# A change to a kernel

A Trainium2 kernel in raw Bass. Each change is traced through the code before it is run; then its result is given, and at the end why.

## The inputs

From the reference program:

~~~python
D_MODEL = 1024
BATCH = 1
SEQ = 512
DEPTH = 2
GRID_W = 64
CTX_LEN = 256
EPS = 1e-6
F32 = jnp.float32
HEAD_DIM = 64
GROUP_W = D_MODEL // 2
D_FF = 256 * ((8 * D_MODEL // 3 + 255) // 256)
N_MOD = 9
NA_HEADS = GROUP_W // HEAD_DIM
NA_WIN_R = 8
NA_WIN_C = 16
NA_QBLK = 16
NA_STRIP = NA_QBLK + NA_WIN_C
SSD_HEADS = GROUP_W // HEAD_DIM
SSD_P = HEAD_DIM
SSD_GROUPS = 2
SSD_STATE = 128
SSD_CONV = 4
SSD_CHUNK = 128
SSD_CONV_CH = GROUP_W + 2 * SSD_GROUPS * SSD_STATE
LRU_W = GROUP_W
LRU_BLOCKS = LRU_W // HEAD_DIM
LRU_BS = LRU_W // LRU_BLOCKS
LRU_CONV = 4
LRU_C = 8.0
DIFF_HEADS = GROUP_W // (2 * HEAD_DIM)
DIFF_QBLK = 128
ROPE_BASE = 10000.0
AB_SPLITS = (GROUP_W, GROUP_W, GROUP_W, GROUP_W, SSD_CONV_CH, 2 * SSD_HEADS)
AB_IN = sum(AB_SPLITS)
CD_SPLITS = (LRU_W, LRU_W, GROUP_W, GROUP_W, GROUP_W)
CD_IN = sum(CD_SPLITS)
kernel_name = 'hybrid_na_ssd_rglru_diffattn_prefix_dit'
~~~

The reference program's inputs, by name, type and shape:

~~~text
x: float32 [1, 512, 1024]
c: float32 [1, 1024]
ctx: float32 [1, 256, 1024]
c_ctx: float32 [1024]
w_mod: float32 [2, 1024, 9216]
b_mod: float32 [2, 9216]
norm_g: float32 [2, 3, 1024]
ffn_w1: float32 [2, 2, 1024, 2816]
ffn_w3: float32 [2, 2, 1024, 2816]
ffn_w2: float32 [2, 2, 2816, 1024]
ab_w_in: float32 [1, 1024, 3088]
ab_w_out: float32 [1, 1024, 1024]
na_q_g: float32 [1, 64]
na_k_g: float32 [1, 64]
na_rpb: float32 [1, 8, 15, 31]
ssd_conv_w: float32 [1, 4, 1024]
ssd_conv_b: float32 [1, 1024]
ssd_dt_bias: float32 [1, 2, 8]
ssd_a_log: float32 [1, 2, 8]
ssd_d: float32 [1, 8]
ssd_norm_g: float32 [1, 512]
cd_w_in: float32 [1, 1024, 2560]
cd_w_out: float32 [1, 1024, 1024]
lru_conv_w: float32 [1, 4, 512]
lru_conv_b: float32 [1, 512]
lru_wa: float32 [1, 2, 8, 64, 64]
lru_ba: float32 [1, 2, 512]
lru_wx: float32 [1, 2, 8, 64, 64]
lru_bx: float32 [1, 2, 512]
lru_lambda: float32 [1, 2, 512]
diff_q_g: float32 [1, 64]
diff_k_g: float32 [1, 64]
diff_lambda: float32 [1, 4, 64]
diff_subln_g: float32 [1, 128]
~~~

## The kernel

This version passes the check below. Parts that the changes do not touch are left out, as marked.

~~~python
from contextlib import ExitStack
import numpy as np
import concourse.bass as bass
import concourse.mybir as mybir
from concourse.alu_op_type import AluOpType as ALU
F32 = mybir.dt.float32
F32R = mybir.dt.float32r
ACT = mybir.ActivationFunctionType
AX = mybir.AxisListType
P = 128
D = 1024
NLAT, NCTX = 512, 256
# ... lines 13 to 60 left out
def build(nc, dr):
    ctx = ExitStack()
    with ctx:
# ... lines 64 to 115 left out
        cv = at("cv", [P, 8, T], w); w += 8 * T
# ... lines 117 to 143 left out
        SET = (TB, SQ)
        sL = [[at(f"sL{s}{d}", [P, 512], SET[s] + 512 * d) for d in range(2)] for s in range(2)]
        sE = [[at(f"sE{s}{d}", [P, 512], SET[s] + 1024 + 512 * d) for d in range(2)] for s in range(2)]
        sE.append([at(f"sE2{d}", [P, 512], SET[d] + 2048) for d in range(2)])
# ... lines 148 to 185 left out
        wdt, wdh, wdl = small("wdt", [P, P]), small("wdh", [P, P], F32R), small("wdl", [P, P], F32R)
        TH = [P, NT, 16]
        dtu, dte, dts, dt2, dtp, dt, dA, ea = (small(n, TH) for n in ("dtu", "dte", "dts", "dt2", "dtp", "dt", "dA", "ea"))
        lnd, lag = dtu, dts
        dAr = at("dAr", [P, 2, 2, 64], FREE)
        acs, tm, dend = (small(n, TH) for n in ("acs", "tm", "dend"))
        cdec = dte
        banks = ctx.enter_context(nc.psum_tensor("banks", [P, 4096], F32))
        G = [banks[:, 1024 * s:1024 * s + 1024] for s in range(2)]
        NP, B67 = banks[:, 2048:3072], banks[:, 3072:4096]
        SC = [banks[:, 1536 * q:1536 * q + 1536] for q in range(2)]
        B6, B7 = B67[:, 0:512], B67[:, 512:1024]
        def sem(name):
            return ctx.enter_context(nc.semaphore(name))
        par_landed, con_landed, x_landed, out_stored = sem("par_landed"), sem("con_landed"), sem("x_landed"), sem("out_stored")
        raw_landed = [sem("raw_landed0"), sem("raw_landed1")]
        hi_done, lo_done, mm_done = sem("hi_done"), sem("lo_done"), sem("mm_done")
        psum_free = [sem("psum_free0"), sem("psum_free1")]
        h_hi, h_ready = sem("h_hi"), sem("h_ready")
        mini_landed = [sem(f"mini_landed{q}") for q in range(len(MINI_GROUPS))]
        gmini_landed = sem("gmini_landed")
        mini_mm, mini_dot = sem("mini_mm"), sem("mini_dot")
        mod_landed = [sem(f"mod_landed{j}") for j in range(3)]
        mod_dot, mod_prod, mod_sum = sem("mod_dot"), sem("mod_prod"), sem("mod_sum")
        scb0_landed, scb0_ready, scb_landed, scb_ready = (sem("scb0_landed"), sem("scb0_ready"), sem("scb_landed"),
                                                          sem("scb_ready"))
        sc_ready, eps_set, prep_done = sem("sc_ready"), sem("eps_set"), sem("prep_done")
        sq_done, ssq_acc, norm_sum, act_chain, rstd_ready = (sem("sq_done"), sem("ssq_acc"), sem("norm_sum"),
                                                             sem("act_chain"), sem("rstd_ready"))
        u_scaled, u_hi, u_ready, u_read, u_gate = (sem(n) for n in ("u_scaled", "u_hi", "u_ready", "u_read", "u_gate"))
        v_ready, xn_hi, xn_ready, pad_set, gate_set = (sem(n) for n in ("v_ready", "xn_hi", "xn_ready", "pad_set", "gate_set"))
        fw[0] = FREE
        t1b = [small(f"t1b{s}", [P, NLAT]) for s in range(2)]
        junk = small("junk", [P, P])
        coef = small("coef", [P, 8, 8])
        dl = small("dl", [P, 8])
        dg = small("dg", [P, 4])
        st2 = small("st2", [P, 4, 8])
        hsq, hrs = small("hsq", [P, 3, 16]), small("hrs", [P, 16])
        qg2 = small("qg2", [P, 2])
        fw[0] = FREE
        onq = [at(f"onq{s}", [P, 512], SQ + 2048 + 512 * s) for s in range(2)]
        onq += [small(f"onq{s + 2}", [P, 512]) for s in range(2)]
        wdt_landed, wdt_hi, wdt_lo, dt_mm, dt_copied, dt_turned, dt_abs, dt_act, dt_set, dve_chain = (
            sem(n) for n in ("wdt_landed", "wdt_hi", "wdt_lo", "dt_mm", "dt_copied", "dt_turned", "dt_abs", "dt_act", "dt_set", "dve_chain"))
        sql_set, kq_sq, kq_sum, kq_ln, kq_rs, kq_done = (sem(n) for n in ("sql_set", "kq_sq", "kq_sum", "kq_ln", "kq_rs", "kq_done"))
        pad_zero, conv_tap, conv_done, cv_ready = (sem(n) for n in ("pad_zero", "conv_tap", "conv_done", "cv_ready"))
        rb_landed, mask_landed, bm_zero, bm_ready = (sem(n) for n in ("rb_landed", "mask_landed", "bm_zero", "bm_ready"))
        vst_ready = sem("vst_ready")
        vt_done, vs_ready, s_done, nmax_ready, p_ready, pn_ready, tr_done, pt_ready, pv_done, inv_ready = (
            sem(n) for n in ("vt_done", "vs_ready", "s_done", "nmax_ready", "p_ready", "pn_ready", "tr_done", "pt_ready",
                             "pv_done", "inv_ready"))
        cat_hi, na_cat = sem("cat_hi"), sem("na_cat")
        tk_done, tk_ready, acs_mm, tm_set, dend_set, dw_set, xw_ready, st_mm, hm_set, h_set = (
            sem(n) for n in ("tk_done", "tk_ready", "acs_mm", "tm_set", "dend_set", "dw_set", "xw_ready",
                             "st_mm", "hm_set", "h_set"))
        r_mm, late_mm, l_ready, e_ready, m_ready, c_ready, y_mm, y_read, gz_done = (
            sem(n) for n in ("r_mm", "late_mm", "l_ready", "e_ready", "m_ready", "c_ready", "y_mm", "y_read", "gz_done"))
        cum_set, gsq_done, gn_sum, gn_rs, vg_ready, gcat_hi, ssd_cat = (
            sem(n) for n in ("cum_set", "gsq_done", "gn_sum", "gn_rs", "vg_ready", "gcat_hi", "ssd_cat"))
        names = ("rope_landed lruw_landed coef_exp coef_set dl_set dl_exp dlam_set dg_set v2_done v2_ready rope_mm "
                 "t1_ready t2_set rope_done gate_mm gate_sig lru_a lru_t lru_a2 lru_m lru_ix lru_q lru_b scan_c scan_l "
                 "lru_h lru_o lru_hi cd_cat s2_done max2_ready p2_ready w_done tr2_done wt_ready pv2_done "
                 "ss_ready rr_ready onr_done on_done oq_done s2_bank oq_hi cd_cat2")
        (rope_landed, lruw_landed, coef_exp, coef_set, dl_set, dl_exp, dlam_set, dg_set, v2_done, v2_ready, rope_mm,
         t1_ready, t2_set, rope_done, gate_mm, gate_sig, lru_a, lru_t, lru_a2, lru_m, lru_ix, lru_q, lru_b, scan_c, scan_l,
         lru_h, lru_o, lru_hi, cd_cat, s2_done, max2_ready, p2_ready, w_done, tr2_done, wt_ready, pv2_done,
         ss_ready, rr_ready, onr_done, on_done, oq_done, s2_bank, oq_hi, cd_cat2) = (sem(n) for n in names.split())
        CD, CDO = BASE["cd_in"], BASE["cd_out"]
        NA2 = 16
        GATES_IN = {4: 0, 7: 1, 9: 2, 11: 3}
        SUM_AT = {(10, 3): 0, (12, 0): 1, (14, 4): 2, (15, 4): 3, (16, 2): 4, (17, 2): 5, (18, 2): 6, (19, 1): 7}
        SWAP_AT = {(12, 4): 0, (13, 5): 1, (15, 7): 2, (16, 6): 3, (17, 6): 4, (18, 6): 5, (19, 6): 6}
        TURN_AT = {(19, 4): 0}
# ... lines 260 to 265 stand in the diff
            return ap.rearrange("p (r w) -> p r w", w=GRID_W)[:, :, c0:c0 + width]
        def vtile(g):
            return vsa[:, g, :] if g < 6 else vsb[:, g - 6, :]
        def heads(col, n, width):
            return col.unsqueeze(2).to_broadcast([P, n, width])
        def group(j):
            return [j in g for g in MINI_GROUPS].index(True)
        IN_PLACE = (1, 3, 4)
        LATE_UP = (2, 3, 5)
        FIRST_TILE = {1: BASE["ab_in"], 2: BASE["ffn1"], 3: BASE["ffn2"], 4: BASE["cd_in"], 5: BASE["ffn3"]}
        def unnormed(n):
            return (hxh, hxl) if n in (2, 5) else (uxh, uxl)
        def shift(n):
            c0 = (n // 3) * NMT + 3 * KC * (n % 3)
            return M[:, c0:c0 + KC, :]
        def late_tokens(buf, ns):
            e = NLAT if ns == T else NLAT // 2
            return ((buf[:, 0:e], 0, e), (buf[:, 512:512 + ns - e], e, ns))
        def by_block(ap):
            return ap.rearrange("p (j h t) -> p j h t", h=2, t=P)
        def from_banks(buf, a, b):
            banks = buf[:].rearrange("p (h q) -> p h q", h=2)[:, :, 0:T // 2]
            return banks.rearrange("p h (j t) -> p j h t", t=P)[:, a // (2 * P):b // (2 * P)]
        block = ctx.enter_context(nc.Block())
        @block.sync
        def _(sp):
            def load(t, slot, src, nk):
                if not (isinstance(t, int) and t < 2):
                    sp.wait_ge(lo_done, t - 1)
                sp.dma_start(raw[slot][:, 0:nk * P], src).then_inc(raw_landed[slot], 16)
            def load_tiles(base, count, dram, nk, row0=0):
                with sp.Fori(0, count // 2) as i:
                    for s in range(2):
                        src = dram[bass.ds(i * 2 + (row0 + s), 1)].rearrange("a p n -> (a p) n")
                        if base == 0:
                            sp.wait_ge(lo_done, i * 2 + (s + 1))
                            src = dram[bass.ds(i * 2 + (row0 + s + 2), 1)].rearrange("a p n -> (a p) n")
                            sp.dma_start(raw[s][:, 0:nk * P], src).then_inc(raw_landed[s], 16)
                        else:
                            load(i * 2 + (base + s), s, src, nk)
            def load_ffn(f, base):
                for h in range(2):
                    b = base + h * (UP + DOWN)
                    r = (f * 2 + h) * UP
                    if b == 0:
                        load_tiles(0, UP - 2, dr["w13"], KC, r)
                    else:
                        load_tiles(b, UP, dr["w13"], KC, r)
                    load_tiles(b + UP, DOWN, dr["w2"], FH, (f * 2 + h) * DOWN)
            sp.dma_start(par[:], dr["par"]).then_inc(par_landed, 16)
            sp.dma_start(scb0[:], dr["ccb"]).then_inc(scb0_landed, 16)
            sp.dma_start(x[:], dr["x"]).then_inc(x_landed, 16)
            for j in range(2 * KC):
                src = dr["wmk"][PE_MINI.index(j)] if j in PE_MINI else dr["wmn"][j]
                sp.dma_start(mini[j][:], src).then_inc(mini_landed[group(j)], 16)
                if j == KC:
                    sp.dma_start(con[:], dr["con"]).then_inc(con_landed, 16)
                if j in (10, 12):
                    s = j // 2 - 5
                    sp.dma_start(raw[s][:, 0:D], dr["w13"][s]).then_inc(raw_landed[s], 16)
            for s in range(2):
                sp.dma_start(gmini[s][:], dr["wmn"][16 + 4 * s:20 + 4 * s].rearrange("t p n -> p t n")).then_inc(gmini_landed, 16)
            sp.dma_start(wdt[:], dr["wdt"]).then_inc(wdt_landed, 16)
            load_ffn(0, BASE["ffn0"])
            load_tiles(AB, AB_IN_T, dr["abin"], KC)
            sp.wait_ge(kq_done, 8)
            for r in range(ROWS):
                base = dr["rpb"]
                src = bass.AP(tensor=base.tensor, offset=RPB_PAD + (7 - r) * RPB_ROW - 1,
                              ap=[[RPB_LEN, 16], [RPB_HEAD, 8], [1, RPB_RUN]])
                sp.dma_start(rb[16 * r:16 * r + 16, :, :], src).then_inc(rb_landed, 16)
            sp.wait_ge(cv_ready, 8)
            sp.dma_start(namask[:], dr["mask"]).then_inc(mask_landed, 16)
            load_tiles(ABO, AB_OUT_T, dr["about"], KC)
# ... lines 340 to 358 left out
        def _(pe):
# ... lines 360 to 400 left out
            def gemm_staggered(t, segs, n, lag=3):
                gsegs = HALVES if segs is SEGS else segs
                for i in range(KC + lag):
                    for s, k in ((0, i), (1, i - lag)):
                        if not 0 <= k < KC:
                            continue
# ... lines 407 to 564 left out
                    mm.then_inc(pv_done, 1)
                pe.wait_ge(kq_done, 8)
                for p in range(NPR + 2):
                    if p < NPR:
                        scores(p)
                    if 0 <= p - 1 < NPR:
                        turn(2 * p - 2)
                    if 0 <= p - 2 < NPR:
                        values(p - 2)
                    if 0 <= p - 1 < NPR:
                        turn(2 * p - 1)
            def ssd_pe():
                pe.wait_ge(cv_ready, 8)
                for q in range(9):
                    if q < 2:
                        pe.wait_ge(vs_ready, 10)
                    else:
                        pe.wait_ge(tk_ready, q - 1)
                    for c in range(4):
                        tt = q if q < 6 else 2 * (q - 6) + c // 2
                        src = cv[:, c if q < 6 else 4 + c % 2, P * tt:P * tt + P]
                        mm = pe.transpose((B6, B7)[q % 2][:, P * c:P * c + P], src, cst("ident"))
                    mm.then_inc(tk_done, 1)
                pe.wait_ge(dt_set, 1)
                pe.wait_ge(na_cat, NPR)
                aout = NP[:, 0:96].rearrange("p (t c) -> p t c", c=16)
                pe.matmul(aout[:, :, 0:8], cst("trif"), dA[:, :, 0:8], start=True, stop=True)
                pe.matmul(aout[:, :, 8:16], cst("trib"), dA[:, :, 8:16], start=True, stop=True)
                pe.matmul(NP[:, 512:608], cst("ones"), dA[:].rearrange("p t c -> p (t c)"), start=True, stop=True
                          ).then_inc(acs_mm, 1)
                pe.wait_ge(dt_set, 2)
                pe.wait_ge(p_ready, NU)
                for d in range(2):
                    pe.matmul(G[0][:, 512 * d:512 * d + 512], dAr[:, d].rearrange("p q k -> p (q k)"),
                              cst(("trif", "trib")[d]).unsqueeze(1).to_broadcast([P, 4, P]), start=True, stop=True).then_inc(acs_mm, 1)
                def group_sum(tt):
                    pe.wait_ge(gsq_done, tt + 1)
                    for c in range(4):
                        mm = pe.matmul((B6, B7)[tt % 2][:, P * (1 + tt // 2):P * (2 + tt // 2)], cst("ones"),
                                       sqg[tt % 2][:, P * c:P * c + P], start=(c == 0), stop=(c == 3))
                    mm.then_inc(gn_sum, 1)
                half = [0, 0]
                def attention_half(s, n):
                    if half[s] == 0:
                        weights_ready(ABO + s, s, ABO // 2)
                        pe.wait_ge(l_ready, 22 + 2 * s)
                    for k in range(half[s], half[s] + n):
                        gemm_step(s, k, KC, xh, xl, HALVES)
                    half[s] += n
                def prep_y(u):
                    tt, g, st = u // 2, u % 2, u % 2
                    if u < 2:
                        if u == 0:
                            pe.wait_ge(tk_ready, 9)
                            pe.wait_ge(cum_set, 2)
                        else:
                            pe.wait_ge(pt_ready, NU)
                    else:
                        pe.wait_ge(l_ready, 2 * (u - 1))
                        pe.wait_ge(m_ready, 2 * (u - 1))
                    if u in SUMS_AT:
                        group_sum(SUMS_AT[u])
                    tk = slice(P * tt, P * tt + P)
                    pe.matmul((B6, B7)[st][:, 0:P], cv[:, 4 + g, tk], cv[:, 6 + g, tk], start=True, stop=True)
                    for d in range(2):
                        pe.matmul(G[st][:, 512 * d:512 * d + 512], pick[:, u:u + 1].to_broadcast([P, P]), cum[d][:],
                                  start=True, stop=True).then_inc(r_mm, 1)
                def late_only(u):
                    for d in range(2):
                        pe.wait_ge(e_ready, 2 * u + d + 1)
                        bank = G[u % 2][:, 512 * d:512 * d + 512]
                        pe.matmul(bank, identr[:], early[:, d, :].unsqueeze(1).to_broadcast([P, 4, P]), start=True, stop=False)
                        pe.matmul(bank, pick[:, u:u + 1].to_broadcast([P, P]), cum[d][:], start=False, stop=True).then_inc(late_mm, 1)
                def y(u):
                    tt, g, st = u // 2, u % 2, u % 2
                    pe.wait_ge(m_ready, 2 * (u + 1))
                    pe.wait_ge(c_ready, 2 * (u + 1))
                    if u == 0:
                        pe.wait_ge(h_set, 10)
                    if g == 0 and tt >= 2:
                        pe.wait_ge(y_read, tt - 1)
                    for hh_ in range(4):
                        h = 4 * g + hh_
                        o = NP[64 * (h % 2):64 * (h % 2) + 64, 512 * (tt % 2) + P * (h // 2):512 * (tt % 2) + P * (h // 2) + P]
                        terms = [(xst[:, tt, 64 * h:64 * h + 64], sL[st][d]) for d in range(2)]
                        for d in range(2):
                            pos = (FWD_SEQ, BWD_SEQ)[d].index(tt)
                            if pos:
                                terms.append((hst[d][pos - 1][:, 64 * h:64 * h + 64], sE[u % 3][d]))
                        for q, (lh, rh_) in enumerate(terms):
                            mm = pe.matmul(o, lh, rh_[:, P * hh_:P * hh_ + P], start=(q == 0), stop=(q == len(terms) - 1))
                    mm.then_inc(y_mm, 1)
                pe.wait_ge(tk_ready, 9)
                pe.wait_ge(dend_set, 2)
                for s in range(5):
                    for d in range(2):
                        e = 2 * s + d
                        tt = (FWD_SEQ, BWD_SEQ)[d][s]
                        pe.wait_ge(xw_ready, e + 1)
                        if s:
                            pe.wait_ge(h_set, e - 1)
                        for g in range(2):
                            mm = pe.matmul(NP[:, 512 * d + 256 * g:512 * d + 256 * g + 256],
                                           bst[:, tt, P * g:P * g + P], xw[e % 2][:, 256 * g:256 * g + 256],
                                           start=True, stop=True)
                        mm.then_inc(st_mm, 1)
                        if e == 5:
                            prep_y(0)
                        if e == 7:
                            late_only(0)
                        if e == 8:
                            prep_y(1)
                late_only(1)
                for u in range(11):
                    if u + 2 < 12:
                        prep_y(u + 2)
                    y(u)
                    if u + 2 < 12:
                        late_only(u + 2)
                attention_half(0, 3)
                group_sum(2)
                y(11)
                group_sum(3)
                attention_half(0, 1)
                group_sum(4)
                attention_half(1, 4)
                group_sum(5)
            def ab_out_pe():
                for k in range(4, KC):
                    pe.wait_ge(ssd_cat, k - 3)
                    for s in range(2):
                        mm = gemm_step(s, k, KC, xh, xl, HALVES)
                        if k == KC - 1:
                            mm.then_inc(mm_done, 1)
                for c in range(2, AB_OUT_T):
                    gemm(ABO + c, c % 2, (ABO + c) // 2, KC, xh, xl, HALVES)
            def ab_pe():
                ab_in_pe()
                na_pe()
                ssd_pe()
                ab_out_pe()
            def gates(p_, d):
                e = 2 * p_ + d
                if e == 0:
                    pe.wait_ge(lruw_landed, 96)
                pe.wait_ge(cv_ready, 8 + p_ + 1)
                if e == 6:
                    pe.wait_ge(kq_ln, 8 + 1)
                for g in range(2):
                    if e:
                        pe.wait_ge(gate_sig, 2 * (e - 1) + g + 1)
                    m = 8 * g + 4 * d + p_
                    for a, b, _s in SEGS:
                        mm = pe.matmul((NP, B67)[g][:, a:b], lruw[m // 3][:, m % 3 * P:m % 3 * P + P], xc[:, p_, a:b],
# ... lines 719 to 883 left out
        def _(act):
# ... lines 885 to 1031 left out
            def ab_in_act():
# ... lines 1033 to 1041 left out
                def silu_conv(i):
                    act.wait_ge(conv_done, i + 1)
                    for a, e, o in ((0, NLAT, 0), (NLAT, T, 3)):
                        ins = act.activation(cv[:, i, a:e], cb[i % 2][:, a + o:e + o], ACT.Silu,
# ... lines 1046 to 1124 left out
            def ssd_act():
# ... lines 1126 to 1138 left out
                for u in range(12):
# ... lines 1140 to 1143 left out
                    for d in range(2):
                        act.wait_ge(r_mm, 2 * u + d + 1)
                        act.activation(sE[u % 3][d][:], G[st][:, 512 * d:512 * d + 512], ACT.Exp).then_inc(e_ready, 1)
# ... lines 1147 to 1385 left out
        def _(dve):
# ... lines 1387 to 1405 left out
            def bias_mods(n):
                c = slice((n // 3) * NMT + 3 * KC * (n % 3), (n // 3) * NMT + 3 * KC * (n % 3) + 3 * KC)
                chain(dve.tensor_tensor(M[:, c, :], M[:, c, :], pr("bmod")[:, c].unsqueeze(2).to_broadcast([P, 3 * KC, 2]),
# ... lines 1409 to 1509 left out
            def prep(n):
# ... lines 1511 to 1515 left out
                g = pr("normg")[:, 8 * n:8 * n + 8].unsqueeze(2).to_broadcast([P, KC, 2])
# ... lines 1517 to 1525 left out
            def gate_dots(i):
# ... lines 1527 to 1535 left out
                if i == 3:
                    chain(dve.tensor_tensor(M[:, 16:24, :], M[:, 16:24, :],
                                            pr("bmod")[:, 16:24].unsqueeze(2).to_broadcast([P, KC, 2]), ALU.add))
# ... lines 1539 to 1593 left out
            def ab_in_dve():
# ... lines 1595 to 1617 left out
                for c in range(2, AB_IN_T):
# ... lines 1619 to 1645 left out
                    if c == 12:
                        dve.wait_ge(dt_turned, 1)
                        bias = pr("dtb").unsqueeze(1).to_broadcast([P, NT, 16])
# ... lines 1649 to 1654 left out
                    if c == 20:
# ... lines 1656 to 1658 left out
                        ab_ = ea[:, 0, :].unsqueeze(1).to_broadcast([P, NT, 16])
# ... lines 1660 to 1697 left out
                    st = nst[:, u % 4, :]
                    nw = 1 if u < 32 else 2
                    dve.wait_ge(p_ready, u + 1)
                    dve.reciprocal(st[:, 4:4 + nw], st[:, 2:2 + nw]).then_inc(inv_ready, 1)
                    dve.wait_ge(inv_ready, u + 1)
                    for w_ in range(nw):
                        r = slice(0, 512) if nw == 1 else slice(256 * w_, 256 * w_ + 256)
                        ins = dve.tensor_scalar(nsP[u % 2][:, r], nsP[u % 2][:, r], st[:, 4 + w_:5 + w_], None, ALU.mult)
                    ins.then_inc(pn_ready, 1)
                def out_lo(p):
                    dve.wait_ge(cat_hi, p + 1)
                    dve.tensor_tensor(cat_view(xl, p), out_bank(p), cat_view(xh, p).bitcast(F32), ALU.subtract
                                      ).then_inc(na_cat, 1)
                for p in range(NPR + 3):
                    for s in range(2):
                        if p < NPR:
                            biased_max(2 * p + s)
                        if 0 <= 2 * p - 1 + s < NU:
                            normalise(2 * p - 1 + s)
                    if 0 <= p - 3 < NPR:
                        out_lo(p - 3)
            def ssd_dve():
                dve.wait_ge(acs_mm, 1)
                chain(dve.tensor_copy(acs[:].rearrange("p t c -> p (t c)"), NP[:, 0:96]))
                dve.tensor_tensor(tm[:].rearrange("p t c -> p (t c)"), NP[:, 512:608], acs[:].rearrange("p t c -> p (t c)"),
                                  ALU.subtract).then_inc(tm_set, 1)
                dve.wait_ge(dt_act, 3)
                chain(dve.tensor_tensor(lag[:], lnd[:], acs[:], ALU.subtract))
                dve.wait_ge(dend_set, 2)
                dve.tensor_tensor(dend[:], dend[:], dt[:], ALU.mult).then_inc(dw_set, 1)
                for d in range(2):
                    dve.wait_ge(acs_mm, d + 2)
                    bank = G[0][:, 512 * d:512 * d + 512].rearrange("p (h i) -> p h i", h=4)
                    dst, full = (ap.rearrange("p (h i) -> p h i", h=4) for ap in (cum[d][:], cumf[d][:]))
                    dve.tensor_tensor(dst, bank, own_block.unsqueeze(2).to_broadcast([P, 4, P]), ALU.mult)
                    chain(dve.tensor_tensor(full[64:128], bank[64:128], own_block[64:128].unsqueeze(2).to_broadcast([64, 4, P]), ALU.mult))
                    dve.tensor_tensor(cum[d][64:128], cumf[d][64:128], cum[d][64:128].bitcast(F32), ALU.subtract
                                      ).then_inc(cum_set, 1)
                for s in range(5):
                    for d in range(2):
                        e = 2 * s + d
                        tt = (FWD_SEQ, BWD_SEQ)[d][s]
                        if s:
                            if e > 2:
                                dve.wait_ge(h_set, e)
                            dve.wait_ge(h_set, e - 1)
                            dve.tensor_tensor(hm[:].rearrange("p (h q) -> p h q", q=64),
                                              hst[d][s - 1].rearrange("p (h q) -> p h q", q=64),
                                              heads(cdec[:, tt, 8 * d:8 * d + 8], 8, 64), ALU.mult).then_inc(hm_set, 1)
                            dve.wait_ge(hm_set, e - 1)
                        dve.wait_ge(st_mm, e + 1)
                        bank = NP[:, 512 * d:512 * d + 512]
                        if s:
                            dve.tensor_tensor(hst[d][s], hm[:], bank, ALU.add).then_inc(h_set, 1)
                        else:
                            dve.tensor_copy(hst[d][s], bank).then_inc(h_set, 1)
                def weights(u):
                    tt, g, st = u // 2, u % 2, u % 2
                    v3 = lambda ap: ap.rearrange("p (h i) -> p h i", h=4)
                    dve.wait_ge(r_mm, 2 * u + 1)
                    for d in range(2):
                        dve.wait_ge(l_ready, 2 * u + d + 1)
                        dve.tensor_tensor(v3(sL[st][d][:]), v3(sL[st][d][:]),
                                          (B6, B7)[st][:, 0:P].unsqueeze(1).to_broadcast([P, 4, P]), ALU.mult).then_inc(m_ready, 1)
                def read_y(tt):
                    dve.wait_ge(y_mm, 2 * tt + 2)
                    for c in range(4):
                        ins = dve.scalar_tensor_tensor(gy[:, c, P * tt:P * tt + P], cv[:, c, P * tt:P * tt + P],
                                                       pr("ssdd")[:, c:c + 1],
                                                       NP[:, 512 * (tt % 2) + P * c:512 * (tt % 2) + P * c + P],
                                                       ALU.mult, ALU.add)
                    ins.then_inc(y_read, 1)
                def gate_y(tt):
# ... lines 1771 to 1780 stand in the diff
                    gate_y(tt)
                for c in range(5):
                    if c < 4:
                        dve.wait_ge(gn_rs, 1)
                        if c >= 2:
                            dve.wait_ge(ssd_cat, c - 1)
                        dve.scalar_tensor_tensor(vg[c % 2][:], gy[:, c, :], pr("ssdg")[:, c:c + 1], rsg[:], ALU.mult, ALU.mult
                                                 ).then_inc(vg_ready, 1)
                    if c >= 1:
                        dve.wait_ge(gcat_hi, c)
                        dve.tensor_tensor(xl[:, 3 + c, 0:T], vg[(c - 1) % 2][:], xh[:, 3 + c, 0:T].bitcast(F32), ALU.subtract
                                          ).then_inc(ssd_cat, 1)
            def cd_consts():
                chain(dve.tensor_scalar(coef[:, 5, :], pr("lam"), -1.0, None, ALU.mult))
                dve.tensor_tensor(coef[:, 0, :], coef[:, 5, :], pr("lam"), ALU.max).then_inc(dl_set, 1)
                for q in range(2):
                    dve.scalar_tensor_tensor(t1b[q][:, 0:64], pr("dlam")[:, 128 * q:128 * q + 64], 1.0,
                                             pr("dlam")[:, 128 * q + 64:128 * q + 128], ALU.mult, ALU.mult,
                                             accum_out=dl[:, q:q + 1]).then_inc(dl_set, 1)
                chain(dve.tensor_scalar(qg2[:, 1:2], pr("dqg"), HD ** -0.5, None, ALU.mult))
                chain(dve.tensor_copy(qg2[:, 0:1], pr("dkg")))
                dve.tensor_scalar(dg[:, 0:1], pr("subg"), 1.0 - LAM_INIT, None, ALU.mult).then_inc(dg_set, 1)
            def cd_coefs():
                dve.wait_ge(coef_exp, 1)
                log1p_exp(coef[:, 1, :], coef[:, 2, :], coef[:, 3, :], coef[:, 4, :], coef[:, 6, :])
                chain(dve.tensor_scalar(coef[:, 5, :], coef[:, 5, :], 0.0, None, ALU.max))
                chain(dve.scalar_tensor_tensor(coef[:, 7, :], coef[:, 6, :], 2.0, coef[:, 5, :], ALU.mult, ALU.add))
                chain(dve.tensor_scalar(coef[:, 6, :], coef[:, 7, :], -8.0, None, ALU.mult))
                dve.tensor_scalar(coef[:, 7, :], coef[:, 7, :], 8.0, None, ALU.mult).then_inc(coef_set, 1)
                dve.wait_ge(dl_exp, 1)
                chain(dve.tensor_tensor(dl[:, 4:5], dl[:, 3:4], dl[:, 2:3], ALU.subtract))
                dve.tensor_scalar(dl[:, 5:6], dl[:, 4:5], -LAM_INIT, None, ALU.add).then_inc(dlam_set, 1)
            def scale_pad(c):
                dve.wait_ge(mm_done, CD + c + 1)
                dve.tensor_copy(pb[:, c, :], G[c][:, T:T + 2])
                for src, a, b in late_tokens(G[c], T):
                    o = 2 if a == 0 else 5
                    ins = dve.tensor_tensor(xpad[c][:, a + o:b + o], src, rstd[:, a:b], ALU.mult)
                ins.then_inc(psum_free[c], 1)
                dve.wait_ge(psum_free[c], CD // 2 + 1)
                for a, b, q in SEGS:
                    o = 2 if a == 0 else 5
                    ins = dve.tensor_scalar(xpad[c][:, a + o:b + o], xpad[c][:, a + o:b + o], pb[:, c, q:q + 1], None, ALU.add)
                ins.then_inc(pad_set, 1)
                split_lo(CD + 2 + c, c, KC)
            def rotate(i):
                dve.wait_ge(rope_mm, i + 1)
                dve.wait_ge(rope_landed, 16)
                if i:
                    dve.wait_ge(rope_done, i)
                dve.tensor_tensor(t2b[:], (B6, B7)[i % 2], rope[:, 1, :], ALU.mult).then_inc(t2_set, 1)
                dve.wait_ge(t2_set, i + 1)
                dve.wait_ge(t1_ready, i + 1)
                ap = k2[:, i, 0:NLAT] if i < 4 else q2[:, i - 4, :]
                dve.tensor_tensor(ap, t1b[i % 2][:], t2b[:], ALU.add).then_inc(rope_done, 1)
            def cd_in_dve():
                def kq_norm(i):
                    dve.wait_ge(kq_rs, 8 + i + 1)
                    ap = k2[:, i, :] if i < 4 else q2[:, i - 4, :]
                    dve.scalar_tensor_tensor(ap, ap, qg2[:, i // 4:i // 4 + 1], rstd[:, 0:T if i < 4 else NLAT],
                                             ALU.mult, ALU.mult).then_inc(kq_done, 1)
                def conv(i):
                    if i < 2:
                        dve.wait_ge(pad_zero, 2)
                        dve.wait_ge(pad_set, i + 1)
                    else:
                        dve.wait_ge(psum_free[i % 2], (CD + i) // 2 + 1)
                        dve.wait_ge(cv_ready, 8 + i - 1)
                    src, dst = xpad[i], cb[i % 2]
                    for k in range(4):
                        tap = pr("lcw")[:, 4 * i + k:4 * i + k + 1]
                        if k == 0:
                            ins = dve.tensor_scalar(dst[:], src[:, 0:771], tap, None, ALU.mult)
# ... lines 1854 to 2016 left out
                for s in range(2):
                    if q + s:
                        dve.wait_ge(mini_dot, 2 * q + s)
                    dot(mini[j][:], s, scb0, M[:, j, s:s + 1]).then_inc(mini_dot, 1)
                if q in (6, 7):
                    split_lo(q - 6, q - 6, KC)
            dve.wait_ge(par_landed, 16)
            dve.wait_ge(mini_mm, 1)
            dve.wait_ge(mini_dot, 2 * len(DVE_MINI))
            pairs = G[0][:, 0:4 * KC].rearrange("p (t s) -> p t s", s=2)
            for js, src in ((slice(1, 14, 2), pairs), (slice(0, 15, 2), M), (slice(15, 16), M)):
                n_ = len(range(16)[js])
                chain(dve.tensor_tensor(M[:, js, :], src[:, js, :], pr("bmod")[:, js].unsqueeze(2).to_broadcast([P, n_, 2]),
                                        ALU.add))
            prep(0)
            norm(0, SEGS, lambda s: None)
            ffn(0, 0, BASE["ffn0"], KC, 0, SEGS, 1)
            norm(1, SEGS, lambda s: s < 2 and scale_tile(s, 1, vT[:, s, :]))
            ab_in_dve()
            na_dve()
            ssd_dve()
            prep(2)
            down(ABO, KC, KC, 1, SEGS, 2)
            norm(2, SEGS, lambda s: (scale_gate, scale_up, hidden)[s](2, SEGS))
            ffn(1, 2, BASE["ffn1"], KC, 20, SEGS, 3)
            norm(3, SEGS, lambda s: (scale_gate, scale_up, hidden)[s](3, SEGS))
            ffn(2, 3, BASE["ffn2"], KC, None, SEGS, 4)
            norm(4, SEGS, lambda s: s < 2 and scale_pad(s))
            cd_in_dve()
            cd_mid_dve()
            prep(5)
            down(CDO, KC, KC, 4, LSEG, 5)
            norm(5, LSEG, lambda s: (scale_gate, scale_up, hidden)[s](5, LSEG))
            ffn(3, 5, BASE["ffn3"], 0, None, LSEG)
        @block.gpsimd
        def _(pool):
            def add_squares(n, ns):
                for j in range(KC - 1):
                    pool.wait_ge(sq_done, 8 * n + j + 1)
                    if j == 0:
                        pool.tensor_copy(ssq[:, 0:ns], sq[0][:, 0:ns]).then_inc(ssq_acc, 1)
                    else:
                        pool.wait_ge(ssq_acc, 7 * n + j)
                        pool.tensor_tensor(ssq[:, 0:ns], ssq[:, 0:ns], sq[j % 2][:, 0:ns], ALU.add
                                           ).then_inc(ssq_acc, 1)
            def prod_mods(it0):
                with pool.Fori(0, FH - 1) as i:
                    for j in range(3):
                        pool.wait_ge(mod_dot, i * 3 + (3 * it0 + j + 1))
                        pool.tensor_tensor(mraw[:, j, :], mraw[:, j, :], scb[:, 1, :], ALU.mult).then_inc(mod_prod, 1)
            def ab_pool():
                pool.wait_ge(rb_landed, 16 * ROWS)
                pool.wait_ge(mask_landed, 16)
                pool.wait_ge(bm_zero, 2)
                for u in range(32):
                    n, h = u // 8, u % 8
                    if u >= 2:
                        pool.wait_ge(nmax_ready, u - 1)
                    row = rb[:, h, 16 - STRIP_OFF[n]:48 - STRIP_OFF[n]]
                    win = bass.AP(tensor=row.tensor, offset=row.offset, ap=[row.ap[0], [RPB_ROW, ROWS], [1, 32]])
                    pool.tensor_tensor(bm[u % 2][:, 0:256].rearrange("p (r c) -> p r c", c=32), win,
                                       namask[:, (0, 1, 1, 2)[n], :].rearrange("p (r c) -> p r c", c=32), ALU.add
                                       ).then_inc(bm_ready, 1)
                pool.wait_ge(dw_set, 1)
                pool.wait_ge(tk_ready, 9)
                for e in range(10):
                    d, tt = e % 2, (FWD_SEQ, BWD_SEQ)[e % 2][e // 2]
                    if e >= 2:
                        pool.wait_ge(st_mm, e - 1)
                    pool.tensor_tensor(xw[e % 2][:].rearrange("p (h q) -> p h q", q=64),
                                       xst[:, tt, :].rearrange("p (h q) -> p h q", q=64),
                                       heads(dend[:, tt, 8 * d:8 * d + 8], 8, 64), ALU.mult).then_inc(xw_ready, 1)
                for u in range(12):
                    tt, g, st = u // 2, u % 2, u % 2
# ... lines 2091 to 2096 stand in the diff
                                           ).then_inc(c_ready, 1)
            def cd_pool():
                for p_ in range(4):
                    for d in range(2):
                        pool.wait_ge(gate_sig, 4 * p_ + 2 * d + 2)
                        pool.tensor_tensor(lI[d][:], lI[d][:], xc[:, p_, :], ALU.mult).then_inc(lru_ix, 1)
                    if p_:
                        pool.wait_ge(lru_h, p_)
                    for d in range(2):
                        pool.wait_ge(lru_a, 2 * p_ + d + 1)
                        pool.tensor_tensor(lX[d][:], lA[d][:], lA[d][:], ALU.mult).then_inc(lru_a2, 1)
                    for d in range(2):
                        pool.wait_ge(lru_q, 2 * p_ + d + 1)
                        pool.wait_ge(lru_ix, 2 * p_ + d + 1)
                        pool.tensor_tensor(lI[d][:], lI[d][:], lR[d][:], ALU.mult).then_inc(lru_b, 1)
                pool.wait_ge(rope_landed, 16)
                for i in range(8):
                    pool.wait_ge(kq_done, 8 + i + 1)
                    pool.wait_ge(dl_set, 3)
                    if i >= 2:
                        pool.wait_ge(rope_done, i - 1)
                    src = k2[:, i, 0:NLAT] if i < 4 else q2[:, i - 4, :]
                    pool.tensor_tensor(t1b[i % 2][:], src, rope[:, 0, :], ALU.mult).then_inc(t1_ready, 1)
            add_squares(0, T)
            prod_mods(0)
            prod_mods(10)
            add_squares(1, T)
            ab_pool()
            add_squares(2, T)
            prod_mods(20)
            prod_mods(30)
            add_squares(3, T)
            add_squares(4, T)
            cd_pool()
            add_squares(5, NLAT)
def host_arrays(a):
    f = np.float32
    def tiles(w_, cols=None):
        k, n = w_.shape
        return np.ascontiguousarray(w_.reshape(k // P, P, n // P, P).transpose(2, 1, 0, 3)).reshape(n // P, P, k)
    def vec(v):
        return np.asarray(v).reshape(-1, P).T
    out = {}
    xt = np.concatenate([a["x"][0], a["ctx"][0]], axis=0).T
    out["x"] = np.ascontiguousarray(xt.reshape(KC, P, T).transpose(1, 0, 2))
    out["wmn"] = np.stack([a["w_mod"][i].T.reshape(NMT, P, D) for i in range(2)]).reshape(2 * NMT, P, D)
    out["wmk"] = tiles(a["w_mod"][0][:, 0:16 * P])[list(PE_MINI)]
    out["ccb"] = np.broadcast_to(np.stack([a["c"][0], a["c_ctx"]])[None], (P, 2, D))
    w13, w2 = [], []
    for i in range(2):
        for h in range(2):
            t1, t3 = tiles(a["ffn_w1"][i, h]), tiles(a["ffn_w3"][i, h])
            w13.append(np.stack([t1, t3], 1).reshape(2 * FC, P, D))
            for q in range(2):
                w2.append(tiles(a["ffn_w2"][i, h][q * FH * P:(q + 1) * FH * P]))
    out["w13"], out["w2"] = np.concatenate(w13), np.concatenate(w2)
    abw, gw = a["ab_w_in"][0], 512
    order = [(2 * gw, 3 * gw), (gw, 2 * gw), (0, gw), (4 * gw, 6 * gw), (3 * gw, 4 * gw)]
    out["abin"] = np.concatenate([tiles(abw[:, p:q]) for p, q in order])
    out["wdt"] = np.ascontiguousarray(abw[:, 6 * gw:].reshape(KC, P, 16).transpose(1, 0, 2)).reshape(P, KC * 16)
    out["about"] = tiles(a["ab_w_out"][0])
    cdw = a["cd_w_in"][0]
    order = [(gw, 2 * gw), (0, gw), (3 * gw, 4 * gw), (2 * gw, 3 * gw), (4 * gw, 5 * gw)]
    out["cdin"] = np.concatenate([tiles(cdw[:, p:q]) for p, q in order])
    out["cdout"] = tiles(a["cd_w_out"][0])
    bd = np.zeros((2, 2, 4, P, P), f)
    for g, n in enumerate(("lru_wa", "lru_wx")):
        for b in range(2):
            bd[g, :, :, 64 * b:64 * b + 64, 64 * b:64 * b + 64] = a[n][0].reshape(2, 4, 2, 64, 64)[:, :, b]
    out["lruw"] = np.ascontiguousarray(bd.reshape(16, P, P).transpose(1, 0, 2)).reshape(P, 16 * P)
    table = np.zeros(RPB_LEN + 16, f)
    table[RPB_PAD:RPB_PAD + 8 * RPB_HEAD] = np.asarray(a["na_rpb"][0]).reshape(-1)
    out["rpb"] = np.stack([np.roll(table, c)[:RPB_LEN] for c in range(16)])
# ... lines 2170 to 2223 left out
~~~

## The check

Each version is built for the chip and then run in the instruction-level simulator with its race detector on. The run must end, and the outputs must be finite and agree with the reference within bounds. A version can fail by a data race, a semaphore race, a deadlock, NaN or inf, wrong values, a read of memory that it has not written, or a refusal by the build. The simulator fills memory that was never written with NaN and refuses most reads of bytes that still belong to an earlier tile. The race detector takes semaphore waits and drains, with what follows from them, as order. Queue order serves between TensorE's matmuls and transposes, except in the row-tile case below; on another engine it does not order a compute instruction's write after an earlier compute instruction's read, whatever the distance. It also counts as data races, when nothing orders them, two engines on one PSUM bank and 32-partition quadrant, reads included; two matmuls from different row tiles of one tiling mode into one bank and quadrant; and two Pool instructions in which different Q7 cores both read or both write the same 16 partitions, the cores being counted from each operand's start partition. A wait on an engine's compute instruction covers its earlier compute instructions. Most reads of SBUF or PSUM bytes last written under another tensor's name are refused, padding included.

## Change 1, to the kernel above

~~~diff
--- before.py
+++ after.py
@@ -260,6 +260,7 @@
         AB = BASE["ab_in"]
         ABO = BASE["ab_out"]
         SUMS_AT = {8: 0, 11: 1}
+        FAR_DVE = [(u, 1) for u in range(1, 12, 2)] + [(10, 1)]
         NU = 40
         NPR = NU // 2
         def strip(ap, n, width, c0):
@@ -1771,10 +1772,19 @@
                     dve.wait_ge(y_read, tt + 1)
                     tk = slice(P * tt, P * tt + P)
                     dve.tensor_tensor(gy[:, :, tk], gy[:, :, tk], zs[:, :, tk], ALU.mult).then_inc(gz_done, 1)
+                def far(u):
+                    tt, g = u // 2, u % 2
+                    for d in range(2):
+                        if (u, d) in FAR_DVE:
+                            dve.wait_ge(e_ready, 2 * u + d + 1)
+                            v = sE[u % 3][d][:].rearrange("p (h i) -> p h i", h=4)
+                            dve.tensor_tensor(v, v, cv[:, 6 + g, P * tt:P * tt + P].unsqueeze(1).to_broadcast([P, 4, P]), ALU.mult
+                                              ).then_inc(c_ready, 1)
                 for u in range(12):
                     if u >= 3 and u % 2 == 1:
                         read_y((u - 3) // 2)
                         gate_y((u - 3) // 2)
+                    far(u)
                     weights(u)
                 for tt in (5,):
                     read_y(tt)
@@ -2091,6 +2101,8 @@
                     if u == 0:
                         pool.wait_ge(na_cat, NPR)
                     for d in range(2):
+                        if (u, d) in FAR_DVE:
+                            continue
                         pool.wait_ge(e_ready, 2 * u + d + 1)
                         v = sE[u % 3][d][:].rearrange("p (h i) -> p h i", h=4)
                         pool.tensor_tensor(v, v, cv[:, 6 + g, P * tt:P * tt + P].unsqueeze(1).to_broadcast([P, 4, P]), ALU.mult
~~~

### Trace

1. Hunks in order.
 - Hunk 1 adds `FAR_DVE`, which holds (1,1), (3,1), (5,1), (7,1), (9,1), (11,1), (10,1). It is a Python list only.
 - Hunk 2 adds `far(u)` on VectorE. It waits `e_ready`, multiplies `sE[u % 3][d]` by a broadcast of `cv[:, 6 + g, ...]` in place, and increments `c_ready`. It is called before `weights(u)`.
 - Hunk 3 makes the Pool loop skip those pairs, so Pool increments `c_ready` 17 times and VectorE 7 times.

2. Total of `c_ready`: 17 + 7 = 24. The TensorE wait is `pe.wait_ge(c_ready, 2 * (u + 1))`, and at u=11 it needs 24. The final total is reachable.

3. Before the change Pool alone incremented `c_ready`, so value 2(u+1) meant that units 0..u were done. Now two engines increment it. Question: can 2(u+1) be met by another set of increments? At u=0 the wait is 2. Pool gives (0,0) and (0,1), both its own. VectorE could give (1,1) early, so the value 2 could be Pool (0,0) plus VectorE (1,1).

4. What holds VectorE back at (1,1)? `far(1)` follows `weights(0)`, whose waits are `r_mm` 1 and `l_ready` 1 and 2. Then `far(1)` waits `e_ready` 4. None of these involves Pool's product for (0,1).

5. Who increments `e_ready` to 4? ScalarE, after `r_mm` 4, from `prep_y(1)`. TensorE issues `prep_y(1)` at e == 8 in the state loop, before `y(0)`. `prep_y(1)` waits `pt_ready` at NU, and `late_only(0)` waits `e_ready` 1 and 2. So no `c_ready` wait by TensorE precedes `prep_y(1)`, and `e_ready` can reach 4 before `y(0)`. The lines of `ssd_act` at 1140 to 1143 are left out; they hold waits before the Exp, which for u=1 could in principle mention `c_ready`. The printed lines show none.

6. Pool's side: (0,0) and (0,1) wait `na_cat` and `e_ready` 1 and 2 and come after the ten `xw` products. The `xw` product for e=9 waits `st_mm` 8, that is, TensorE's e=7 state matmul. `prep_y(1)` comes after e=8's matmul, which waits `xw_ready` 9. Pool's (0,0) thus begins around e=9, close in time to VectorE's `far(1)`. VectorE must finish its state loop (`st_mm` 10) before `weights(0)`, so it also runs after `xw_ready` 10. The Pool products for (0,0) and (0,1) are then concurrent with `weights(0)` and `far(1)`, with no wait between.

7. Does the `m_ready` wait in `y(0)` close it? `pe.wait_ge(m_ready, 2 * (u + 1))` covers `weights(0)` only, not (0,1) of Pool. For `y(0)` the unit is tt=0; whichever direction has a position above zero reads `sE[0][d]`. If d=1 is read, TensorE reads bytes that Pool is still writing in place.

8. A later trip, u=4: the wait is 10. Intended are Pool 0..4 with VectorE (1,1) and (3,1), which is 8 + 2. VectorE's `far(5)` needs `e_ready` 12, from `prep_y(5)`, issued after `y(2)`. TensorE issues `prep_y(5)` before `late_only(5)` and after `y(3)`'s predecessor steps, that is, at loop u=3 ahead of `y(3)`. Then VectorE's (5,1) may precede Pool's (4,1) and fill the count for `y(4)`. The same substitution recurs.

9. Odd units: `y(1)` needs 4, from Pool (0,0), (0,1), (1,0) and VectorE (1,1). VectorE's next is (3,1), after `prep_y(3)`, issued at loop u=1 before `y(1)`. So `y(1)` can also be met without Pool's (1,0).

10. The remaining places. The operand is legal: VectorE with two SBUF inputs, in place, partitions 0 to 127, the same dtype and form as Pool's product. `e_ready` 2u+d+1 orders it after the Exp. Reuse of `sE[u % 3]` by ScalarE at u+3 depends on omitted waits and `r_mm`: `prep_y(u+3)` follows `y(u)` in TensorE's queue, and `y(u)` waits `c_ready`, whose meaning is now loose too.

11. Deadlock: `far(u)` waits `e_ready` 2u+2, from `prep_y(u)`, which waits `l_ready` and `m_ready` 2(u-1), units already passed by VectorE. For u=10 and 11, `read_y(4)` before `far(11)` needs `y_mm` 10, that is `y(9)`, whose increments come from `far(9)` and Pool. No cycle appears.

12. Weighing: two engines increment one counter with no order between them, and TensorE's threshold can be met by different increments. The semaphore check meets this on every schedule, since it judges order and not timing. A data race on `sE` between Pool's write and TensorE's read is the consequence and ranks second. The forecast is a semaphore race on `c_ready`.

Verdict before the run: it fails with a semaphore race (chance of passing: 6 in 100).

### Result

The version failed with a semaphore race.

~~~text
SemaphoreRace: PE (I-3656) waits for semaphore $201 c_ready >= 2, which can be met by Pool (I-14246) (incremented it to 1), Pool (I-14248) (incremented it to 2) and also by Pool (I-14246) (incremented it to 1), DVE (I-12191) (incremented it to 4): on hardware the wait may pass after either.
~~~

## Trying a fix

Step 3 found it: in y(0), PE I-3656 waits for $201 c_ready >= 2, meant for Pool I-14246 and I-14248. DVE I-12191, from far(1), can replace I-14248. Pool must count alone; m_ready from weights(u) already covers far(u), without another semaphore.

~~~diff
--- before.py
+++ after.py
@@ -640,5 +640,5 @@
                     tt, g, st = u // 2, u % 2, u % 2
                     pe.wait_ge(m_ready, 2 * (u + 1))
-                    pe.wait_ge(c_ready, 2 * (u + 1))
+                    pe.wait_ge(c_ready, 2 * (u + 1) - sum(v <= u for v, _d in FAR_DVE))
                     if u == 0:
                         pe.wait_ge(h_set, 10)
@@ -1779,6 +1779,5 @@
                             dve.wait_ge(e_ready, 2 * u + d + 1)
                             v = sE[u % 3][d][:].rearrange("p (h i) -> p h i", h=4)
-                            dve.tensor_tensor(v, v, cv[:, 6 + g, P * tt:P * tt + P].unsqueeze(1).to_broadcast([P, 4, P]), ALU.mult
-                                              ).then_inc(c_ready, 1)
+                            dve.tensor_tensor(v, v, cv[:, 6 + g, P * tt:P * tt + P].unsqueeze(1).to_broadcast([P, 4, P]), ALU.mult)
                 for u in range(12):
                     if u >= 3 and u % 2 == 1:
~~~

Only Pool increments c_ready now, and y(u) waits for 2, 3, 5, 6, 8, 9, 11, 12, 14, 15, 16, 17, exactly Pool's totals. The m_ready wait at 2 * (u + 1) follows weights(u), hence far(u) on VectorE. Reuse of sE at u + 3 follows y(u) through r_mm. No semaphore is added. The remaining risk is a left-out wait on c_ready that still expects the old total of 24; the printed lines show none. Chance of passing: 88 in 100.

The patched version passed the check.

The run confirms that the patched version passes the check; it was not run on a chip. The patch cures the fault: Pool alone counts on `c_ready`, and the existing `m_ready` wait covers `far(u)`. The seven products stay on VectorE, and no order is added beyond what `y(u)` needs. The two hunks were tested only together. The pass also shows that no left-out wait needed the old total of 24.

## Why change 1 failed

The check's rule decides: a wait for a count is a semaphore race when an increment that it did not count can stand in for one that it counted and is ordered neither after the wait nor after the increments that it counted. VectorE's (1,1) is ordered neither after the wait in `y(0)` nor after Pool's (0,1). Before the change, Pool alone incremented `c_ready`, in its own order, so each value named its products. A chip could be harmed (not run): by the Trainium skill's overview the engines are independent processors, so an even `y(u)` may read an `sE` buffer that Pool is still multiplying. By the printed lines the wait in `y(9)` can be met early too, since `far(10)` has no `read_y` before it and `prep_y(10)` is issued before `y(8)`. The unprinted sequences decide which directions each `y(u)` reads.

The trace in hindsight. Steps 3 to 6 decided it. Step 9 is false: "`y(1)` can also be met without Pool's (1,0)". `far(3)` follows `read_y(0)`, which waits for `y_mm` 2, so `y(1)` has already run; in the failing version the value 4 at `y(1)` takes three Pool products, (1,0) among them, beside VectorE's (1,1). Step 8 stands, since `far(5)` follows `read_y(1)`, which needs only `y_mm` 4, from `y(3)`. Step 5 rested on left-out ScalarE lines and step 7 on unprinted sequences; the result settles the first doubt for the reported pair. The early read of `sE`, which step 12 ranks second, has the same root, and the patched version's waits cover both writers.

To carry over. When part of a loop's work moves to a second engine that increments the same semaphore, check at each threshold whether a later increment of either engine can stand in for an earlier one of the other, following the waits that precede each increment and those that precede the threshold wait.
